# A change to a kernel

A Trainium2 kernel in raw Bass. Each change is traced through the code before it is run; then its result is given, and at the end why.

## The inputs

From the reference program:

~~~python
D_MODEL = 1024
BATCH = 1
SEQ = 256
DEPTH = 2
ATTN_HEADS = 8
ATTN_KV_HEADS = 2
ATTN_HEAD_DIM = D_MODEL // ATTN_HEADS
ATTN_WIDTH = ATTN_HEADS * ATTN_HEAD_DIM
ATTN_KV_WIDTH = ATTN_KV_HEADS * ATTN_HEAD_DIM
ATTN_ROT_DIM = ATTN_HEAD_DIM // 4
IDX_HEADS = 8
IDX_DIM = 64
IDX_ROT_DIM = IDX_DIM // 4
INDEX_TOPK = 256
Q_BLOCK = 128
ROPE_THETA = 500000.0
GDN_HEADS = 8
GDN_DK = 128
GDN_DV = 128
GDN_QK_WIDTH = GDN_HEADS * GDN_DK
GDN_WIDTH = GDN_HEADS * GDN_DV
GDN_QKV_WIDTH = 2 * GDN_QK_WIDTH + GDN_WIDTH
CONV_K = 4
CHUNK = 64
N_BRANCH = 2
NORM_EPS = 1e-6
IN_SPLITS = [
    ATTN_WIDTH,
    ATTN_KV_WIDTH,
    ATTN_KV_WIDTH,
    ATTN_WIDTH,
    IDX_HEADS * IDX_DIM,
    IDX_DIM,
    IDX_HEADS,
    GDN_QKV_WIDTH,
    GDN_WIDTH,
    GDN_HEADS,
    GDN_HEADS,
    N_BRANCH * D_MODEL,
]
IN_COLS = sum(IN_SPLITS)
IN_SPLIT_IDX = [sum(IN_SPLITS[:i + 1]) for i in range(len(IN_SPLITS) - 1)]
N_MIXERS = 4
HEADS_PER_GROUP = 4
NSA_HEADS = HEADS_PER_GROUP
def setup_inputs(seed=0):
    out = dict(first_inputs(seed))
    for name, value in second_inputs(seed + 1).items():
        if name != "x":
            out[name + "_2"] = value
    return out
def setup_inputs(seed=0):
    import zlib
    import numpy as np
    out = dict(_drawn_inputs(seed))
    spreads = {}
    factors = {'gdn_norm_gain': 2.714,
     'nsa_qk_gain_2': 4.113,
     'diff_qk_gain_2': 3.167,
     'gla_norm_2': 3.37,
     'hgrn_norm_2': 3.337,
     'ple_norm_2': 38.636,
     'diff_lambda_2': 4.219,
     'diff_norm_2': 5.619,
     'norm_ffn_2': 3.002}
    for name, (base, spread) in spreads.items():
        noise = np.random.default_rng([zlib.crc32(name.encode()), seed]).standard_normal(out[name].shape)
        drawn = base * np.exp(spread * noise) if base else spread * noise
        out[name] = __import__('jax').numpy.asarray(drawn.astype(out[name].dtype))
    for name, factor in factors.items():
        out[name] = (out[name] * factor).astype(out[name].dtype)
    return out
~~~

## The kernel

This version passes the check below. Parts that the changes do not touch are left out, as marked.

~~~python
import math
from contextlib import ExitStack
import numpy as np
import concourse.bass as bass
from concourse import mybir
P = 128
S = 256
T = S // P
D = 1024
KD = D // P
DEPTH = 2
F32 = mybir.dt.float32
# ... lines 13 to 34 left out
NE = 8
# ... lines 36 to 49 left out
def blocks_kernel(nc, A, out):
    ctx = ExitStack()
    with ctx:
        sems = {}
        def sem(name):
            if name not in sems:
                sems[name] = ctx.enter_context(nc.semaphore(name))
            return sems[name]
# ... lines 58 to 86 left out
        HT = ht_t[:, :].rearrange("p (k s) -> p k s", k=KD)
        xn_t = sb("xn", T * D)
# ... lines 89 to 159 left out
        RSTDT = scales_t[:, :]
        AREA = 22720
        area = sb("area", AREA)
        def view(a, n):
            assert a + n <= AREA
            return area[:, a:a + n]
        psum = ctx.enter_context(nc.psum_tensor("psum", [P, 8, 512], F32))
        PS = psum[:, :, :]
# ... lines 168 to 173 left out
            def do(self, ins):
                self.n += 1
                ins.then_inc(self.own, 1)
                self.eng.wait_ge(self.own, self.n)
            def after(self, ins, name):
                told[name] = told.get(name, 0) + 1
                self.eng.wait_ge(signal(name), reached(name, told[name]))
            def passing(self, ins, name):
                told[name] = told.get(name, 0) + 1
        BANK = {"ba": (2,), "qkv": (0, 2), "p1": (0,), "zb": (2, 0), "gate": (2, 0), "out": (2, 0), "out2": (0, 2),
                "pg": (0, 2), "pp": (8,), "ffn": (4, 6)}
        TILES, LOADS = [], []
        def half_view(n, shape):
            k, w = shape
            r = slot_of(n)
            return ring[:, r * HALF:r * HALF + k * w].rearrange("p (k w) -> p k w", k=k)
        def kview(w):
            return w.rearrange("(k p) n -> p k n", p=P)
        def tile(group, w, c0, n, evac, nk=KD):
            per = nk if nk * n <= HALF else nk // 2
            first = len(LOADS)
            for k in range(0, nk, per):
                LOADS.append(((per, n), [(None, kview(w)[:, k:k + per, c0:c0 + n])]))
            if group[0] in BANK:
                bank = BANK[group[0]][sum(1 for d in TILES if d["group"] == group) % len(BANK[group[0]])]
            else:
                bank = 2 * (len(TILES) % 2)
            TILES.append(dict(group=group, n=n, c0=c0, evac=evac, first=first, halves=nk // per, per=per, nk=nk,
                              end=len(LOADS), bank=bank))
# ... lines 203 to 205 left out
        def pair(group, w, evac):
            first = len(LOADS)
# ... lines 208 to 210 left out
            for i in range(2):
                bank = BANK[group[0]][i] if group[0] in BANK else 2 * (len(TILES) % 2)
# ... lines 213 to 215 left out
        def pieced(group, w, pieces, narrow=None):
            n = sum(b - a for a, b in pieces)
            per = KD if KD * n <= HALF else KD // 2
            first = len(LOADS)
            for k in range(0, KD, per):
                parts, c = [], 0
# ... lines 222 to 225 left out
            TILES.append(dict(group=group, n=n, c0=pieces[0][0], pieces=pieces, evac="act", first=first, halves=KD // per,
                              per=per, nk=KD, end=len(LOADS), narrow=narrow is not None,
                              bank=2 * (len(TILES) % 2) if narrow is None else narrow))
# ... lines 229 to 294 left out
        def evacuated(g):
            kind, (name, L) = TILES[g]["evac"], TILES[g]["group"]
            if name in ("out", "out2"):
                return "x_updated", {"out": (1, 3), "out2": (7, 13)}[name][L] + TILES[g]["c0"] // 512
            return "gemm_out_" + kind, sum(1 for d in TILES[:g + 1] if d["evac"] == kind and d["group"][0] not in ("out", "out2"))
# ... lines 300 to 304 left out
        def landed(eng, n):
            eng.wait_ge(sem(f"landed{slot_of(n)}"), LANDED[n])
        def used(n):
            return n + 1
        def gemm_begin(pe, g):
            before = [b for b in range(g) if TILES[b]["bank"] == TILES[g]["bank"]]
            if before:
                name, value = evacuated(before[-1])
                pe.wait_ge(sem(name), value)
        def gemm_steps(pe, gs, lhs, fresh=None, fine=False):
            for g in gs:
                d = TILES[g]
                gemm_begin(pe, g)
                for h in range(d["halves"]):
# ... lines 319 to 321 left out
                    for k in range(d["per"]):
# ... lines 323 to 330 left out
                        if fine or (k + 1) % max(1, d["per"] // 4) == 0:
                            if k == d["per"] - 1:
                                last.then_inc(sem("weights_used"), 1)
# ... lines 334 to 381 left out
        def bc(ap, shape):
            return ap.to_broadcast(shape)
# ... lines 384 to 399 left out
        def norm_act(s, n):
# ... lines 401 to 416 left out
            if n < DEPTH:
                s.eng.wait_ge(sem("unscaled_used"), unscaled_used(n, SPREAD_AT) + 1)
                s.after(nc.scalar.activation(RSTDT, SCALES, ACT.Copy).then_inc(sem("norm_scales_out"), 1), "norm_scales_out")
# ... lines 420 to 434 left out
        def gained_residual_dve(s, name, L, n, gain):
            for half, g in enumerate(group(name, L)):
                d = TILES[g]
                s.eng.wait_ge(sem("weights_used"), used(d["end"] - 1))
# ... lines 439 to 482 left out
        def scaled_dve(s, L):
            s.eng.wait_ge(sem("norm_scales_out"), L + 1)
            for k in range(KD):
                if k < KD - 1:
                    s.eng.wait_ge(sem("unscaled_used"), unscaled_used(L, k))
                else:
                    s.eng.wait_ge(sem("weights_used"), used(TILES[group("ba", L)[0]]["end"] - 1))
                ins = nc.vector.tensor_tensor(HT[:, k, :], HT[:, k, :], RSTDT, ALU.mult).then_inc(sem("ht_ready"), 1)
# ... lines 491 to 536 left out
        U = view(0, T * (QKV0)).rearrange("p (t c) -> p t c", t=T)
# ... lines 538 to 540 left out
        def proj1_pe(pe, L, p1):
            for g in group("ba", L):
# ... lines 543 to 546 left out
                for k in range(KD):
# ... lines 548 to 550 left out
                    last.then_inc(sem("unscaled_used" if k < KD - 1 else "weights_used"), 1)
# ... lines 552 to 557 left out
            def sums(hq):
                if L + hq == 0:
                    pe.wait_ge(sem("consts_ready"), 1)
                pe.wait_ge(sem("gdn_squares"), 2 * L + hq + 1)
                for b in range(4):
                    last = nc.tensor.matmul(PS[:, 4 + b, :], ONES, (SQ, RN)[hq][:, 512 * b:512 * b + 512],
                                            start=True, stop=True)
                last.then_inc(sem("gdn_sums"), 1)
            for i, g in enumerate(group("qkv", L)):
# ... lines 567 to 570 left out
                for j in range(4):
                    for k in range(KD):
# ... lines 573 to 579 left out
                        if j == 3 and k % 4 == 3:
                            last.then_inc(sem("weights_used"), 1)
# ... lines 582 to 597 left out
        def proj1_act(s, L, p1):
# ... lines 599 to 610 left out
            for g in group("ba", L):
                s.eng.wait_ge(sem("weights_used"), used(TILES[g]["end"] - 1))
# ... lines 613 to 627 left out
            for j, g in enumerate(group("qkv", L)):
                s.eng.wait_ge(sem("weights_used"), used(TILES[g]["end"] - 1))
                src = acc(g).rearrange("p b (j s) -> p (b j) s", j=2)
                s.after(nc.scalar.activation(XC[:, 4 * j:4 * j + 4, 3:3 + S], src, ACT.Copy).then_inc(sem("gemm_out_act"), 1), "gemm_out_act")
# ... lines 632 to 665 left out
        SG = [xn_t[:, 1024 * i:1024 * i + 1024].rearrange("p (t c) -> p t c", t=T) for i in range(2)]
        def woven_act(s, names, L):
            for name in names:
                for i, g in enumerate(group(name, L)):
# ... lines 670 to 672 left out
                    s.eng.wait_ge(sem("weights_used"), used(d["end"] - 1))
                    a, b = d["c0"], d["c0"] + d["n"]
                    if name == "p1":
                        parts = [(U[:, :, max(a, lo):min(b, hi)], max(a, lo), min(b, hi), f) for lo, hi, f in
                                 ((0, Z0, ACT.Copy), (Z0, QI0, ACT.Silu), (QI0, QKV0, ACT.Copy))
                                 if max(a, lo) < min(b, hi)]
                    elif name == "zb":
                        parts = [(P1B[:, :, a - ZB0:b - ZB0], a, b, ACT.Silu)]
                    else:
                        if i >= 2:
                            s.eng.wait_ge(sem("gated"), 4 * L + i - 1)
                        parts = [(SG[i % 2], a, b, ACT.Sigmoid)]
                    for dst, lo, hi, f in parts[:-1]:
                        s.do(nc.scalar.activation(dst, acc(g)[:, :, lo - a:hi - a], f))
                    dst, lo, hi, f = parts[-1]
# ... lines 688 to 690 left out
        def woven_dve(s, names, L):
            for name in names:
                for i, g in enumerate(group(name, L)):
                    for half in range(TILES[g]["halves"]):
# ... lines 695 to 698 left out
                        if name == "gate" and half == 1:
                            s.eng.wait_ge(sem("gemm_out_act"), evacuated(g)[1])
# ... lines 701 to 707 left out
        def rope_part(s, L, n):
            parts = {4: (0, 0), 5: (0, 1), 9: (1, 0), 10: (1, 1)}
            if n in parts:
# ... lines 711 to 713 left out
                s.eng.wait_ge(sem("gemm_out_act"), evacuated(group("p1", L)[3 * heads])[1])
# ... lines 715 to 727 left out
        def conv_dve(s, L, p1):
# ... lines 729 to 736 left out
            for j, g in enumerate(group("qkv", L)):
# ... lines 738 to 761 left out
                s.eng.wait_ge(sem("gemm_out_act"), evacuated(g)[1])
# ... lines 763 to 1241 left out
        def dsa_act(s, L, n0):
            yield
            for i, (a, b) in enumerate(((0, 8), (8, 15))):
                s.eng.wait_ge(sem("dsa_transposed"), 2 * L + i + 1)
                s.after(nc.scalar.activation(TT[:, a:b, :], banks(4, 4).rearrange("p (b s) -> p b s", b=8)[:, 0:b - a, :],
                                             ACT.Copy).then_inc(sem("dsa_TT"), 1), "dsa_TT")
# ... lines 1248 to 1306 left out
        def mix_pe(pe, name, L, k, n=None, rest=()):
            blocks = [(lambda t, j=j: MIX[:, t, j * P:(j + 1) * P]) for j in range(KD)]
            def half_product(g, h):
# ... lines 1310 to 1318 left out
                last.then_inc(sem("weights_used"), 1)
# ... lines 1320 to 1339 left out
        def residual_dve(s, name, L, n, gain):
            gs = group(name, L)
            for i, g in enumerate(gs):
                d = TILES[g]
                s.eng.wait_ge(sem("weights_used"), used(d["end"] - 1))
# ... lines 1345 to 1379 left out
        def u_pe(pe, L, fresh):
            gs = group("u", L)
# ... lines 1382 to 1385 left out
            pe.wait_ge(sem("gemm_out_act"), evacuated(gs[0])[1])
# ... lines 1387 to 1397 left out
            pe.wait_ge(sem("gemm_out_act"), evacuated(gs[1])[1])
# ... lines 1399 to 1404 left out
            pe.wait_ge(sem("gemm_out_act"), evacuated(gs[2])[1])
# ... lines 1406 to 1408 left out
        def u_out(s, g):
            d = TILES[g]
            s.eng.wait_ge(sem("weights_used"), used(d["end"] - 1))
# ... lines 1412 to 1420 left out
        def u_act(s, L):
            gs = group("u", L)
# ... lines 1423 to 1443 left out
            s.after(nc.scalar.activation(TT[:, 4, :], PS[:, 4, 0:S], ACT.Copy).then_inc(sem("m_TT"), 1), "m_TT")
# ... lines 1445 to 1447 left out
        def u_dve(s, L):
# ... lines 1449 to 1470 left out
            s.eng.wait_ge(sem("gemm_out_act"), evacuated(group("u", L)[-1])[1])
# ... lines 1472 to 1475 left out
        def fill_pe(pe, L):
            for g in group("fill", L):
# ... lines 1478 to 1481 left out
                for t in range(T):
                    for k in range(KD):
                        last = nc.tensor.matmul(acc(g)[:, t, :], ht_lhs(k, t), w[:, k, :], start=k == 0, stop=k == KD - 1)
                        if (t, k) == (T - 1, KD - 1):
                            last.then_inc(sem("weights_used"), 1)
# ... lines 1487 to 1551 left out
        def cmp_pe(pe, L):
# ... lines 1553 to 1556 left out
            for l in range(8):
                for q in range(4):
                    last = nc.tensor.matmul(PS[32 * q:32 * q + 32, 6, 0:256], CX[:, 8 * q + l, :],
                                            half_view(CMPW[L] + q, (8, 256))[:, l, :], start=l == 0, stop=l == 7)
                    if l == 7:
                        last.then_inc(sem("weights_used"), 1)
# ... lines 1563 to 1601 left out
        def cmp_act(s, L):
            s.eng.wait_ge(sem("weights_used"), used(CMPW[L] + 3))
            s.after(nc.scalar.activation(HSB, PS[:, 6, 0:256], ACT.Copy).then_inc(signal("cmp_part_out"), 1), "cmp_part_out")
# ... lines 1605 to 1622 left out
            s.after(nc.scalar.activation(KCT, PS[:, 6, 0:P], ACT.Copy).then_inc(signal("cmp_kT_out"), 1), "cmp_kT_out")
# ... lines 1624 to 1638 left out
            s.after(nc.scalar.activation(PCT, PS[:, 6, 0:2 * P].rearrange("p (t q) -> p t q", t=T), ACT.Copy).then_inc(signal("cmp_pT_out"), 1), "cmp_pT_out")
# ... lines 1640 to 1657 left out
        def cmp_dve(s, L):
# ... lines 1659 to 1680 left out
            s.after(nc.vector.tensor_tensor(c8, c8, bc(CMAX.unsqueeze(2), [P, 8, 32]), ALU.subtract).then_inc(signal("cmp_shifted"), 1), "cmp_shifted")
# ... lines 1682 to 1708 left out
        OUTS_OF = ((0, 0), (1, 1), (2, 2), (3, 4), (5, 6))
# ... lines 1710 to 1726 left out
        def attention_pe(pe, L):
            n, o = 2 * T + 7 * L, 2 * T + 5 * L
            for kind, i in ATTN_ORDER:
# ... lines 1730 to 1750 left out
                elif kind != "exp":
                    first, second = OUTS_OF[i]
                    c, family, t, which = SCORES_OF[first]
                    maps = len(score_maps(first))
# ... lines 1755 to 1763 left out
                    else:
                        pe.wait_ge(sem("at_PT"), o + i + 1)
                        if i == 3:
                            pe.wait_ge(sem("gemm_out_act"), evacuated(group("fill", L)[3])[1])
# ... lines 1768 to 1776 left out
        def attention_act(s, L):
            n, o = 2 * T + 7 * L, 2 * T + 5 * L
            for kind, i in ATTN_ORDER:
# ... lines 1780 to 1787 left out
                elif kind != "scores":
                    first, second = OUTS_OF[i]
                    c, family, t, which = SCORES_OF[first]
                    w = len(score_maps(first)) * (t + 1) * P
                    if kind == "turn":
                        s.eng.wait_ge(sem("at_transposed"), o + i + 1)
                        s.after(nc.scalar.activation(PT2[:, c, 0:w], banks(4 + 2 * c, 2)[:, 0:w], ACT.Copy)
                                .then_inc(sem("at_PT"), 1), "at_PT")
                yield
        def attention_dve(s, L):
            n, o = 2 * T + 7 * L, 2 * T + 5 * L
            for kind, i in ATTN_ORDER:
# ... lines 1800 to 1812 left out
                elif kind == "turn":
                    first, second = OUTS_OF[i]
                    c, family, t, which = SCORES_OF[first]
                    maps = len(score_maps(first))
                    if family == "nsa":
                        s.eng.wait_ge(sem("at_exp"), n + first + 1)
# ... lines 1819 to 1832 left out
                elif kind == "outs":
                    first, second = OUTS_OF[i]
                    c, family, t, which = SCORES_OF[first]
                    if family == "nsa":
                        s.eng.wait_ge(sem("m_gates"), 3 * L + 1)
                        s.eng.wait_ge(sem("at_out"), o + i + 1)
                        maps = len(score_maps(first))
# ... lines 1840 to 1898 left out
        GE = [v.rearrange("p (l s) -> p l s", l=8) for v in (view(16560, 8 * S), view(18608, 8 * S), xn_t[:, :])]
# ... lines 1900 to 1906 left out
        def sums(s, f):
            for t in range(T):
                ins = nc.vector.tensor_tensor_scan(BSUM[f][:, t * P:(t + 1) * P], ONES,
                                                   LOGF[:, f, t * P:(t + 1) * P], 0.0, ALU.mult, ALU.add)
                if (f, t) == (2, 1):
                    s.after(ins.then_inc(sem("hg_sums"), 1), "hg_sums")
                else:
                    s.do(ins)
        def gaps(s, eng, f, name):
            for l in range(8):
# ... lines 1917 to 1920 left out
                s.do(eng.tensor_tensor(e[:, :, 0, :], border, b[:, :, 0, :], ALU.subtract))
                if l < 7:
                    s.do(eng.tensor_tensor(e[:, :, 1, :], b[:, :, 1, :], border, ALU.subtract))
# ... lines 1924 to 1960 left out
        def gla_pe(pe, L):
            def out(u):
# ... lines 1963 to 1967 left out
                if u == 8:
                    pe.wait_ge(sem("gla_first_out"), L + 1)
                    pe.wait_ge(sem("gemm_out_act"), evacuated(group("fill", L)[2])[1])
                dst = PS[:, 3, (4 * t + h) * HD:(4 * t + h + 1) * HD]
                part = [slice(32 * b, 32 * b + 32) for b in range(4)]
# ... lines 1973 to 1982 left out
            for u in range(16):
# ... lines 1984 to 1986 left out
                r = slice(r0, r0 + w)
# ... lines 1988 to 1994 left out
                blk = [slice(t * P + 32 * b, t * P + 32 * b + 32) for b in range(4)]
                part = [slice(32 * b, 32 * b + 32) for b in range(4)]
# ... lines 1997 to 2017 left out
        def gla_act(s, L):
            for u in range(16):
                if u == 10:
                    s.eng.wait_ge(sem("gla_out"), 16 * L + 8)
                    s.after(nc.scalar.activation(MIX[:, :, 512:768], PS[:, 3, :].rearrange("p (t c) -> p t c", t=T),
                                                 ACT.Copy).then_inc(sem("gla_first_out"), 1), "gla_first_out")
# ... lines 2024 to 2027 left out
                s.after(nc.scalar.activation(PARTS[u % 3][:, 64:64 + n], PS[:, u % 2, 192:192 + n], ACT.Copy)
# ... lines 2029 to 2062 left out
        def post_dve(s, L):
            def by_head(c0, c1):
                return MIX[:, :, c0:c1].rearrange("p t (g d) -> p t g d", d=HD)
            for i, name in enumerate(("early", "late")):
# ... lines 2067 to 2074 left out
                    s.do(nc.vector.tensor_tensor(by_head(256, 512), by_head(256, 512), bc(st[:, :, 0:4].unsqueeze(3), [P, T, 4, HD]), ALU.mult))
                    s.after(nc.vector.tensor_tensor(by_head(256, 512), by_head(256, 512), gain(G12[:, L, 0, :], 4), ALU.mult)
                            .then_inc(sem("mix_ready"), 1), "mix_ready")
                    s.do(nc.vector.tensor_tensor(by_head(512, 768), by_head(512, 768), bc(st[:, :, 4:8].unsqueeze(3), [P, T, 4, HD]), ALU.mult))
                    s.eng.wait_ge(sem("gates_scaled"), 2 * L + 1)
                    s.do(nc.vector.tensor_tensor(MIX[:, :, 512:768], MIX[:, :, 512:768], U2[:, :, GOG0:GOG0 + 256], ALU.mult))
                else:
                    s.do(nc.vector.tensor_tensor(by_head(768, D), LATE, bc(st.unsqueeze(3), [P, T, 4, HD]), ALU.mult))
                    s.eng.wait_ge(sem("gates_scaled"), 2 * L + 2)
                    s.after(nc.vector.tensor_tensor(MIX[:, :, 768:D], MIX[:, :, 768:D], U2[:, :, ROG0:ROG0 + 256], ALU.mult)
                            .then_inc(sem("mix_ready"), 1), "mix_ready")
# ... lines 2086 to 2091 stand in the diff
            def columns(g, first):
                d = TILES[g]
                gemm_begin(pe, g)
                if first:
                    pe.wait_ge(sem("ht_ready"), fresh + 4)
                for h in range(2):
                    landed(pe, d["first"] + h)
                for j in range(4):
                    for k in range(KD):
                        if first and j == 0:
                            pe.wait_ge(sem("ht_ready"), fresh + k + 1)
                        last = nc.tensor.matmul(
                            acc(g)[:, j // 2, (j % 2) * S:(j % 2) * S + S],
                            half_view(d["first"] + k // 4, (4, 512))[:, k % 4, j * P:(j + 1) * P], HT[:, k, :],
                            start=k == 0, stop=k == KD - 1)
                        if j == 3 and k % 4 == 3:
                            last.then_inc(sem("weights_used"), 1)
                    if first and j == 0:
                        rstd_ready(pe, n)
                        for t in range(T):
# ... lines 2112 to 2120 stand in the diff
                    for t in range(T):
                        last = nc.tensor.matmul(PS[:, 2 * dh + t, :], HFT[:, 2 * i + k, t * P:(t + 1) * P],
                                                w[:, k, 512 * dh:512 * dh + 512], start=i + k == 0,
                                                stop=i == 13 and k == 1)
                return last
            pe.wait_ge(sem("norm_scales_out"), DEPTH + 1)
            for i in range(12):
                landed(pe, DOWN[L] + i)
                if i % 2 == 0:
                    pe.wait_ge(sem("gemm_out_dve"), evacuated(gs[i + 1])[1])
                down(i, 0)
                down(i, 1).then_inc(sem("weights_used"), 1)
            pe.wait_ge(sem("gemm_out_dve"), evacuated(gs[13])[1])
            ple_turn_pe(pe, L, 7)
            for i in (12, 13):
                landed(pe, DOWN[L] + i)
                last = down(i, 0)
            last.then_inc(sem("ffn_left"), 1)
            down(12, 1).then_inc(sem("weights_used"), 1)
            norm_pe(pe, n + 1, 0)
            down(13, 1).then_inc(sem("weights_used"), 1)
            pe.wait_ge(sem("ple_pT"), L + 1)
            ple_unit(pe, L, 0, 0, 7).then_inc(sem("ple_unit"), 1)
        def ffn_act(s, L, n):
# ... lines 2145 to 2169 stand in the diff
                else:
                    s.eng.wait_ge(sem("weights_used"), used(DOWN[L] + 13))
                xs = X[:, :, 512 * half:512 * half + 512]
                s.after(nc.vector.tensor_tensor(xs, xs, PS[:, 2 * half:2 * half + 2, :], ALU.add).then_inc(sem("x_updated"), 1), "x_updated")
                if half == 0:
                    unscaled_dve(s, n, gain, 0)
            s.eng.wait_ge(sem("ple_unit"), 1)
            s.after(nc.vector.tensor_copy(PR[:, 0, 0:512], PS[:, 7, :]).then_inc(sem("ple_out_dve"), 1), "ple_out_dve")
        PP = view(13704, T * PLE).rearrange("p (t c) -> p t c", t=T)
        PPT = view(13704 + 512, 2 * S).rearrange("p (k s) -> p k s", k=2)
# ... lines 2180 to 2182 left out
        def ple_turn_pe(pe, L, bank):
            pe.wait_ge(sem("ple_loaded"), 16 * (L + 1))
            transposes([(lambda t, j=j: PP[:, t, j * P:(j + 1) * P]) for j in range(2)], bank).then_inc(sem("ple_T"), 1)
        def ple_turn_act(s, L, bank):
            s.eng.wait_ge(sem("ple_T"), L + 1)
            s.after(nc.scalar.activation(PPT, PS[:, bank, :].rearrange("p (k s) -> p k s", k=2), ACT.Copy)
                    .then_inc(sem("ple_pT"), 1), "ple_pT")
        def ple_unit(pe, L, i, t, bank, c=0, w=512):
            n = TILES[group("pp", L)[i]]["first"]
            landed(pe, n)
            for k in range(2):
                last = nc.tensor.matmul(PS[:, bank, 0:w], PPT[:, k, t * P:(t + 1) * P],
                                        half_view(n, (2, 512))[:, k, c:c + w], start=k == 0, stop=k == 1)
            return last
        def ple_pe(pe, L, fresh):
            g0, g1 = group("pg", L)
            d = TILES[g1]
            if L == 0:
                ple_unit(pe, L, 0, 1, 3).then_inc(sem("weights_used"), 1)
# ... lines 2202 to 2205 left out
                ple_unit(pe, L, 1, 1, 7).then_inc(sem("weights_used"), 1)
            else:
# ... lines 2208 to 2210 left out
                gemm_begin(pe, g1)
                pe.wait_ge(sem("ple_out_act"), 4)
                for h in range(2):
                    landed(pe, d["first"] + h)
                for t in range(T):
                    for k in range(KD):
                        last = nc.tensor.matmul(PS[:, 2 + t, :], ht_lhs(k, t), half_view(d["first"] + k // 4, (4, 512))[:, k % 4, :],
                                                start=k == 0, stop=k == KD - 1)
                        if t == 1 and k % 4 == 3:
                            last.then_inc(sem("weights_used"), 1)
# ... lines 2221 to 2224 left out
        def ple_act(s, L):
            g0, g1 = group("pg", L)
            if L == 0:
                s.eng.wait_ge(sem("weights_used"), used(TILES[group("pp", L)[0]]["first"]))
                s.after(nc.scalar.activation(PR[:, 1, 0:512], PS[:, 3, :], ACT.Copy).then_inc(sem("ple_out_act"), 1), "ple_out_act")
            else:
                s.eng.wait_ge(sem("ple_unit"), 4)
                s.after(nc.scalar.activation(PR[:, 0, 512:1024], PS[:, 3, :], ACT.Copy).then_inc(sem("ple_out_act"), 1), "ple_out_act")
            s.eng.wait_ge(sem("weights_used"), used(TILES[g0]["end"] - 1))
# ... lines 2234 to 2239 left out
            if L == 0:
                s.eng.wait_ge(sem("weights_used"), used(TILES[g1]["end"] - 1))
                gate(g1, 512)
            else:
                s.eng.wait_ge(sem("ple_unit"), 5)
                s.after(nc.scalar.activation(SGP[:, 0, 512:1024], PS[:, 2, :], ACT.Sigmoid, scale=RSTD[:, 0:1]).then_inc(sem("ple_out_act"), 1), "ple_out_act")
                s.eng.wait_ge(sem("weights_used"), used(TILES[g1]["end"] - 1))
                s.after(nc.scalar.activation(SGP[:, 1, 512:1024], PS[:, 3, :], ACT.Sigmoid, scale=RSTD[:, 1:2]).then_inc(sem("ple_out_act"), 1), "ple_out_act")
        def ple_dve(s, L):
            def add(x, tmp, gate, product, name):
                s.do(nc.vector.tensor_tensor(tmp, gate, product, ALU.mult))
                s.after(nc.vector.tensor_tensor(x, x, tmp, ALU.add).then_inc(sem(name), 1), name)
            g0, g1 = group("pg", L)
            s.eng.wait_ge(sem("gemm_out_act"), evacuated(g0)[1])
            s.eng.wait_ge(sem("ple_out_act"), (1, 3)[L])
            add(X[:, :, 0:512], TMP, SGP[:, :, 0:512], PR[:, :, 0:512], ("x_updated", "out_ready")[L])
            if L == 0:
                s.eng.wait_ge(sem("gemm_out_act"), evacuated(g1)[1])
# ... lines 2258 to 2260 left out
                s.eng.wait_ge(sem("weights_used"), used(TILES[group("pp", L)[1]]["first"]))
                add(X[:, 1, 512:1024], TMP[:, 1, :], SGP[:, 1, 512:1024], PS[:, 7, :], "x_updated")
            else:
# ... lines 2264 to 2266 left out
                for c in range(2):
                    s.eng.wait_ge(sem("ple_unit"), 6 + c)
                    cols = slice(512 + 256 * c, 768 + 256 * c)
# ... lines 2270 to 2311 left out
        def expert_used(eng, r, e, j):
            if r == 0:
                eng.wait_ge(sem("weights_used"), e * PER_EXPERT + (MOE0 + j))
            else:
                eng.wait_ge(sem("o_used"), e * PER_EXPERT + (j + (r - 1) * NE * PER_EXPERT))
        PASS = dict(placed=1, weighed=1, placedT=2, PWT=2, PWE=NE + 1, YE=3 * NE + 3, YT=NE + 1, gather=NE + 1, XG=NE + 1,
                    scatter=2 * NE + 2, added=2 * NE + 2, gate=NE, up=NE, sg=2 * NE, h=2 * NE,
                    HT=2 * NE, down=2 * NE)
# ... lines 2320 to 2344 left out
        def route_dve(s):
# ... lines 2346 to 2356 left out
            s.after(nc.vector.tensor_tensor(EXPL, LOGX[:, :, 0:NE], bc(TOP[:, :, 0:1], [P, T, NE]), ALU.subtract).then_inc(signal("moe_shifted"), 1), "moe_shifted")
# ... lines 2358 to 2361 left out
        def normed_act(s):
            rstd_ready(s.eng, 7)
            for t in range(T):
                ins = nc.scalar.activation(XN[:, t, :], X[:, t, :], ACT.Copy, scale=RSTD[:, t:t + 1])
# ... lines 2366 to 2409 left out
        def used_up(ins, r, loads=1):
            ins.then_inc(sem(("weights_used", "o_used", "o_used")[r]), loads)
        def wide(pe, r, e, q, k0, k1, tokens):
            for k in range(k0, k1):
                for p in (1, 0) if (q, k) == (0, 0) else (0, 1):
# ... lines 2415 to 2417 left out
                    if (q, k) == (1, 0):
                        pe.wait_ge(ms("sg"), 2 * e + (p + 1) + past("sg", r))
# ... lines 2420 to 2445 left out
        def down(pe, r, e, i0, i1):
            for i in range(i0, i1):
                if i % 14 == 0:
                    pe.wait_ge(ms("HT"), 2 * e + (i // 14 + 1) + past("HT", r))
# ... lines 2450 to 2466 left out
        def first_pe(pe):
# ... lines 2468 to 2475 left out
            def scatter(g, t, bank=6):
                for dh in range(2):
                    last = nc.tensor.matmul(PS[:, bank + dh, :], PWG[:, g, t * P:(t + 1) * P],
# ... lines 2479 to 2536 left out
            ple_unit(pe, 1, 0, 1, 0).then_inc(sem("weights_used"), 1)
        def pass_pe(pe, r):
# ... lines 2539 to 2546 left out
            def scatter(t, bank=6):
                for dh in range(2):
                    last = nc.tensor.matmul(PS[:, bank + dh, :], PWE[0:CAP, t * P:(t + 1) * P],
# ... lines 2550 to 2587 left out
        def silu_act(act, r, e):
            for p in range(2):
# ... lines 2590 to 2593 left out
                nc.scalar.activation(HE[:, p], PS[:, 3 * p:3 * p + 3, 0:PIECE], ACT.Silu).then_inc(ms("sg"), 1)
        def rows_act(act, r, e):
            for b in range(BLOCKS):
# ... lines 2597 to 2600 left out
                nc.scalar.activation(YE[:, b, :], PS[:, b, 0:256], ACT.Copy).then_inc(ms("YE"), 1)
        def first_act(s):
# ... lines 2603 to 2620 left out
            s.after(nc.scalar.activation(PR[:, 0, 0:512], PS[:, 3, :], ACT.Copy).then_inc(sem("ple_out_act"), 1), "ple_out_act")
            root_table(s)
            count = busiest(act)
            act.wait_ge(sem("weights_used"), used(MOE1))
            s.after(nc.scalar.activation(PR[:, 1, 0:512], PS[:, 0, :], ACT.Copy).then_inc(sem("ple_out_act"), 1), "ple_out_act")
            return count
        def pass_act(s, r):
            act = s.eng
            for half in range(2):
                act.wait_ge(ms("placedT"), half + 1 + past("placedT", r))
                bank = 2 + 2 * half
                nc.scalar.activation(PWT[0:CAP, 4 * half:4 * half + 4],
                                     PS[0:CAP, bank:bank + 2, :].rearrange("p b c -> p (b c)")
                                     .rearrange("p (e s) -> p e s", e=NE // 2), ACT.Copy).then_inc(ms("PWT"), 1)
# ... lines 2635 to 2643 left out
        def inner_dve(dve, r, e, p):
# ... lines 2645 to 2648 left out
            dve.wait_ge(ms("sg"), 2 * e + (p + 1) + past("sg", r))
            nc.vector.tensor_tensor(HE[:, p], HE[:, p], PS[:, 3 * p:3 * p + 3, 0:PIECE], ALU.mult).then_inc(ms("h"), 1)
            dve.wait_ge(ms("h"), 2 * e + (p + 1) + past("h", r))
            nc.vector.transpose(HET[:, p].rearrange("p b n -> p (b n)"), HE[:, p].rearrange("p b n -> p (b n)")).then_inc(ms("HT"), 1)
        def first_dve(s):
# ... lines 2654 to 2662 left out
            def add(g, t, bank=6):
                dve.wait_ge(ms("scatter"), 2 * g + t + 1)
                nc.vector.tensor_tensor(X[:, t, :], X[:, t, :], banks(bank, 2), ALU.add).then_inc(ms("added"), 1)
# ... lines 2666 to 2699 left out
            def add(e, t):
                dve.wait_ge(ms("scatter"), scattered("scatter", r, e, t + 1))
                nc.vector.tensor_tensor(X[:, t, :], X[:, t, :], banks(6, 2), ALU.add).then_inc(ms("added"), 1)
# ... lines 2703 to 2730 left out
        def overflow(eng, body, count=None):
# ... lines 2732 to 2828 left out
        def setup_dve(s):
# ... lines 2830 to 2839 left out
            s.after(nc.vector.tensor_tensor(LBE[:, 2:4], lb[:, :, 1], LBM, ALU.subtract).then_inc(sem("setup_sums"), 1), "setup_sums")
# ... lines 2841 to 2864 left out
        def _(sp):
# ... lines 2866 to 2868 left out
            for n, load in enumerate(LOADS):
                if load is None:
                    if freed_before(n):
                        sp.wait_ge(sem("weights_used"), freed_before(n))
# ... lines 2873 to 2878 left out
                shape, parts = load
                if n >= RING:
                    sp.wait_ge(sem("weights_used"), freed_before(n))
                for j, src in parts:
# ... lines 2883 to 2887 left out
                    sp.dma_start(dst, src).then_inc(sem(f"landed{slot_of(n)}"), 16)
                if n == MOE1:
                    overflow(sp, lambda: (sp.wait_ge(sem("weights_used"), used(MOE1)), pass_loads(sp, 1), pass_loads(sp, 2)))
            rows_out = out.rearrange("b (t p) d -> p (b t) d", p=P)
            for i, (t0, t1, c0, c1) in enumerate(((0, 2, 0, 512), (0, 1, 512, 1024), (1, 2, 512, 768), (1, 2, 768, 1024))):
                sp.wait_ge(sem("out_ready"), i + 1)
                sp.dma_start(rows_out[:, t0:t1, c0:c1], X[:, t0:t1, c0:c1]).then_inc(sem("out_written"), 16)
# ... lines 2895 to 3069 left out
~~~

## The check

Each version is built for the chip and then run in the instruction-level simulator with its race detector on. The run must end, and the outputs must be finite and agree with the reference within bounds. A version can fail by a data race, a semaphore race, a deadlock, NaN or inf, wrong values, a read of memory that it has not written, or a refusal by the build. The simulator fills memory that was never written with NaN and refuses most reads of bytes that still belong to an earlier tile. The race detector takes semaphore waits and drains, with what follows from them, as order. Queue order serves between TensorE's matmuls and transposes, except in the row-tile case below; on another engine it does not order a compute instruction's write after an earlier compute instruction's read, whatever the distance. It also counts as data races, when nothing orders them, two engines on one PSUM bank and 32-partition quadrant, reads included; two matmuls from different row tiles of one tiling mode into one bank and quadrant; and two Pool instructions in which different Q7 cores both read or both write the same 16 partitions, the cores being counted from each operand's start partition. A wait on an engine's compute instruction covers its earlier compute instructions. Most reads of SBUF or PSUM bytes last written under another tensor's name are refused, padding included.

## Change 1, to the kernel above

~~~diff
--- before.py
+++ after.py
@@ -2086,6 +2086,23 @@
                 yield
         HFT = view(0, (FF // P) * S).rearrange("p (k s) -> p k s", s=S)
         SGF = [view(7168 + 1024 * i, 1024).rearrange("p (j s) -> p j s", j=4) for i in range(2)]
+        HSC = xn_t[:, :].rearrange("p (k s) -> p k s", k=KD)
+        WSUM = [[view(a + 1024 * i, 1024).rearrange("p (k c) -> p k c", k=4) for i in range(4)] for a in (9216, 14728)]
+        HSUM = [view(18824 + 512 * i, 512).rearrange("p (k s) -> p k s", k=4) for i in range(4)]
+        FPART = [[view(20872 + 768 * i + 256 * j, 256).rearrange("p (j s) -> p j s", j=2) for j in range(3)] for i in range(2)]
+        IN0, IN1, TOK0, TOK1 = slice(0, 256), slice(256, 512), slice(0, P), slice(P, S)
+        def kept_by_scalar(i):
+            return 1 + 3 * (i // 2 - 1) + (1 if i % 2 == 0 else 3)
+        def gated_by_scalar(f):
+            return 1 + 3 * (f - 1) + 2 if f > 0 else 1
+        def read_by_vector(i, n):
+            return 2 + 3 * (i - 2) + n - (1 if i > 12 else 0)
+        def summed_by_vector(i):
+            return i - 1 if i < 4 else 2 + 3 * (i - 3)
+        def ffn_halves(g):
+            return [half_view(TILES[g]["first"] + h, (4, 512)) for h in range(2)]
+        def ffn_parts(i):
+            return [PS[:, 4 * (i % 2) + q, 0:256].rearrange("p (j s) -> p j s", j=2) for q in range(4)]
         def ffn_pe(pe, L, n):
             gs = group("ffn", L)
             fresh = fresh_from(n)
@@ -2112,9 +2129,38 @@
                             last = nc.tensor.matmul(SCALES[:, t * P:(t + 1) * P], bc(RSTD[:, t:t + 1], [P, P]), IDENT,
                                                     start=True, stop=True)
                         last.then_inc(sem("unscaled_used"), 1)
-            for f in range(7):
-                columns(gs[2 * f], f == 0)
-                columns(gs[2 * f + 1], False)
+            columns(gs[0], True)
+            columns(gs[1], False)
+            def product(out, w, h):
+                for j in range(2):
+                    for k in range(4):
+                        last = nc.tensor.matmul(out[:, j, :], w[:, k, j * P:(j + 1) * P], h[:, k, :],
+                                                start=k == 0, stop=k == 3)
+                return last
+            def seven(i):
+                g = gs[i]
+                d = TILES[g]
+                lo, hi = ffn_halves(g)
+                s1, s2, s3, s4 = WSUM[i % 2]
+                t1, t2, t3, t4 = HSUM
+                a, b, c, e = ffn_parts(i)
+                gemm_begin(pe, g)
+                for h in range(2):
+                    landed(pe, d["first"] + h)
+                product(a, lo[:, :, IN0], HSC[:, 0:4, TOK0]).then_inc(sem("ffn_product"), 1)
+                pe.wait_ge(sem("ffn_by_vector"), summed_by_vector(i))
+                product(b, s2, t2).then_inc(sem("ffn_product"), 1)
+                product(c, s1, t1).then_inc(sem("ffn_product"), 1)
+                product(e, s3, t3).then_inc(sem("ffn_product"), 1)
+                pe.wait_ge(sem("ffn_by_scalar"), kept_by_scalar(i))
+                product(a, hi[:, :, IN0], HSC[:, 4:8, TOK0]).then_inc(sem("ffn_product"), 1)
+                pe.wait_ge(sem("ffn_by_vector"), read_by_vector(i, 1))
+                product(b, s4, HSC[:, 4:8, TOK1]).then_inc(sem("weights_used"), 1)
+                pe.wait_ge(sem("ffn_by_vector"), read_by_vector(i, 2))
+                product(c, hi[:, :, IN1], t4).then_inc(sem("weights_used"), 1)
+            pe.wait_ge(sem("ffn_by_vector"), summed_by_vector(2))
+            for i in range(2, 14):
+                seven(i)
             def down(i, dh):
                 w = half_view(DOWN[L] + i, (2, D))
                 for k in range(2):
@@ -2145,25 +2191,78 @@
             gs = group("ffn", L)
             s.eng.wait_ge(sem("unscaled_used"), KD * DEPTH + 1)
             s.after(nc.scalar.activation(RSTDT, SCALES, ACT.Copy).then_inc(sem("norm_scales_out"), 1), "norm_scales_out")
-            for f in range(7):
-                s.eng.wait_ge(sem("gemm_out_dve"), evacuated(gs[2 * f])[1])
-                s.after(nc.scalar.activation(SGF[f % 2], SGF[f % 2], ACT.Silu).then_inc(sem("ffn_gated"), 1), "ffn_gated")
+            s.eng.wait_ge(sem("gemm_out_dve"), evacuated(gs[0])[1])
+            s.after(nc.scalar.activation(SGF[0], SGF[0], ACT.Silu).then_inc(sem("ffn_by_scalar"), 1), "ffn_by_scalar")
+            for i in range(2, 14):
+                f, parts = i // 2, ffn_parts(i)
+                s.eng.wait_ge(sem("ffn_product"), 5 * (i - 2) + 1)
+                if i > 3:
+                    s.eng.wait_ge(sem("gemm_out_dve"), evacuated(gs[i - 2])[1])
+                s.after(nc.scalar.activation(FPART[i % 2][0], parts[0], ACT.Copy).then_inc(sem("ffn_by_scalar"), 1), "ffn_by_scalar")
+                if i % 2 == 0:
+                    s.eng.wait_ge(sem("gemm_out_dve"), evacuated(gs[i])[1])
+                    s.after(nc.scalar.activation(SGF[f % 2], SGF[f % 2], ACT.Silu).then_inc(sem("ffn_by_scalar"), 1), "ffn_by_scalar")
             ple_turn_act(s, L, 7)
         def ffn_dve(s, L, n, gain):
             gs = group("ffn", L)
             scales = bc(RSTDT.unsqueeze(1), [P, 4, S])
             def columns(g):
                 return acc(g).rearrange("p b (j s) -> p (b j) s", j=2)
+            add = nc.vector.tensor_tensor
+            def sums(i):
+                if i > 3:
+                    s.eng.wait_ge(sem("weights_used"), used(TILES[gs[i - 2]]["first"]))
+                for h in range(2):
+                    landed(s.eng, TILES[gs[i]]["first"] + h)
+                lo, hi = ffn_halves(gs[i])
+                s1, s2, s3, s4 = WSUM[i % 2]
+                s.do(add(s1, lo[:, :, IN1], hi[:, :, IN1], ALU.add))
+                s.do(add(s2, s1, lo[:, :, IN0], ALU.subtract))
+                s.do(add(s3, lo[:, :, IN0], lo[:, :, IN1], ALU.subtract))
+                s.after(add(s4, hi[:, :, IN0], s2, ALU.subtract).then_inc(sem("ffn_by_vector"), 1), "ffn_by_vector")
+            def quarters(i, out):
+                kept, both, three = FPART[i % 2]
+                a, b, c, e = ffn_parts(i)
+                s.eng.wait_ge(sem("ffn_by_scalar"), kept_by_scalar(i))
+                s.eng.wait_ge(sem("ffn_product"), 5 * (i - 2) + 2)
+                s.after(add(both, b, kept, ALU.add).then_inc(sem("ffn_by_vector"), 1), "ffn_by_vector")
+                s.eng.wait_ge(sem("ffn_product"), 5 * (i - 2) + 3)
+                s.after(add(three, c, both, ALU.add).then_inc(sem("ffn_by_vector"), 1), "ffn_by_vector")
+                s.eng.wait_ge(sem("ffn_product"), 5 * (i - 2) + 4)
+                s.do(add(both, e, both, ALU.add))
+                s.do(add(out[:, 2:4, TOK1], e, three, ALU.add))
+                s.eng.wait_ge(sem("ffn_product"), 5 * (i - 2) + 5)
+                s.do(add(out[:, 0:2, TOK0], a, kept, ALU.add))
+                s.eng.wait_ge(sem("weights_used"), used(TILES[gs[i]]["first"]))
+                s.do(add(out[:, 0:2, TOK1], b, three, ALU.add))
+                s.eng.wait_ge(sem("weights_used"), used(TILES[gs[i]]["end"] - 1))
+                return add(out[:, 2:4, TOK0], c, both, ALU.add)
             s.eng.wait_ge(sem("norm_scales_out"), DEPTH + 1)
-            for f in range(7):
-                s.eng.wait_ge(sem("weights_used"), used(TILES[gs[2 * f]]["end"] - 1))
-                s.after(nc.vector.tensor_tensor(SGF[f % 2], columns(gs[2 * f]), scales, ALU.mult)
-                        .then_inc(sem("gemm_out_dve"), 1), "gemm_out_dve")
-                s.eng.wait_ge(sem("ffn_gated"), f + 1)
-                s.do(nc.vector.tensor_tensor(SGF[f % 2], SGF[f % 2], scales, ALU.mult))
-                s.eng.wait_ge(sem("weights_used"), used(TILES[gs[2 * f + 1]]["end"] - 1))
-                s.after(nc.vector.tensor_tensor(HFT[:, 4 * f:4 * f + 4, :], columns(gs[2 * f + 1]), SGF[f % 2], ALU.mult)
-                        .then_inc(sem("gemm_out_dve"), 1), "gemm_out_dve")
+            s.do(add(HSC, HT, bc(RSTDT.unsqueeze(1), [P, KD, S]), ALU.mult))
+            t1, t2, t3, t4 = HSUM
+            s.do(add(t1, HSC[:, 0:4, TOK1], HSC[:, 0:4, TOK0], ALU.subtract))
+            s.do(add(t2, HSC[:, 4:8, TOK1], t1, ALU.subtract))
+            s.do(add(t3, HSC[:, 4:8, TOK1], HSC[:, 0:4, TOK1], ALU.subtract))
+            s.do(add(t4, HSC[:, 4:8, TOK0], t2, ALU.subtract))
+            s.eng.wait_ge(sem("weights_used"), used(TILES[gs[0]]["end"] - 1))
+            s.after(add(SGF[0], columns(gs[0]), scales, ALU.mult).then_inc(sem("gemm_out_dve"), 1), "gemm_out_dve")
+            sums(2)
+            s.eng.wait_ge(sem("ffn_by_scalar"), gated_by_scalar(0))
+            s.do(add(SGF[0], SGF[0], scales, ALU.mult))
+            sums(3)
+            s.eng.wait_ge(sem("weights_used"), used(TILES[gs[1]]["end"] - 1))
+            s.after(add(HFT[:, 0:4, :], columns(gs[1]), SGF[0], ALU.mult).then_inc(sem("gemm_out_dve"), 1), "gemm_out_dve")
+            for i in range(2, 14):
+                f = i // 2
+                out = SGF[f % 2] if i % 2 == 0 else HFT[:, 4 * f:4 * f + 4, :]
+                last = quarters(i, out)
+                if i % 2:
+                    s.do(last)
+                    s.eng.wait_ge(sem("ffn_by_scalar"), gated_by_scalar(f))
+                    last = add(out, out, SGF[f % 2], ALU.mult)
+                s.after(last.then_inc(sem("gemm_out_dve"), 1), "gemm_out_dve")
+                if i + 2 < 14:
+                    sums(i + 2)
             for half in range(2):
                 if half == 0:
                     s.eng.wait_ge(sem("ffn_left"), 1)
~~~

### Trace

1. Hunks in the diff's order.
 - Hunk 1: `HSC` over `xn_t`; `WSUM`, `HSUM`, `FPART` over `area`; index helpers; `ffn_parts(i)` on banks `4*(i%2)+q`.
 - Hunk 2: PE keeps `columns` for gs[0] and gs[1], and runs `seven(i)` for i=2..13, with `ffn_product`, `ffn_by_vector`, `ffn_by_scalar`, `weights_used`.
 - Hunk 3, ACT: Silu on gs[0], then for each i a copy of `parts[0]` into `FPART[i%2][0]`, and a Silu on even i. `ffn_gated` goes.
 - Hunk 3, DVE: builds `HSC`, T sums and W sums, then `quarters`; `landed` is now awaited on DVE.

2. Space. `HFT` is 28·256 = 7168 elements, 0..7168. `SGF` runs to 9216. `WSUM[0]` is 9216..13312. `PP` and `PPT` hold 13704..14728. `WSUM[1]` is 14728..18824, `HSUM` 18824..20872, `FPART` 20872..22408, against `AREA = 22720`. No overlap. `HSC` is 8·256 = 2048 = `T * D`. PP's early DMA stays outside the new views.

3. Is the algebra right? With A11=lo/IN0, A12=hi/IN0, A21=lo/IN1, A22=hi/IN1 and B from `HSC`: s1=A21+A22, s2=s1−A11, s3=A11−A21, s4=A12−s2; t1=B12−B11, t2=B22−t1, t3=B22−B12, t4=B21−t2.
 - Products: a=A11·B11, b=s2·t2, c=s1·t1, e=s3·t3; later a=A12·B21, b=s4·B22, c=A22·t4.
 - `hi[:, :, IN0]` meets `HSC[:, 4:8, TOK0]`, which is A12·B21.
 - `both`=U2, `three`=U2+P5, then `both`=U2+P7. C22=e+three, C11=a+kept, C12=b+three. C21=c+both, with t4 negated so that the plus sign is correct. This is the Winograd form.
 - `three` is taken before `both` is overwritten. Scale: `HSC` already carries `RSTDT`, so tiles 2..13 rightly drop `scales`; tiles 0 and 1 keep one factor each.

4. `ffn_by_vector` counts. sums(2)→1, sums(3)→2. Trip i=2: both 3, three 4, sums(4) 5. Trip i=3: 6, 7, sums(5) 8. Trips 2..11 each add three, so 32 after i=11; i=12 gives 33, 34; i=13 gives 35, 36.
 - `read_by_vector(2,1)`=3, (3,2)=7, (12,1)=33, (13,1)=2+33+1−1=35, (13,2)=36.
 - `summed_by_vector`: 1, 2, 5, 8, and 32 for i=13. All agree.

5. `ffn_by_scalar` counts. gs[0] Silu 1; i=2 copy 2, Silu 3; i=3 copy 4; i=4 copy 5, Silu 6. `kept_by_scalar(2,3,4)` = 2, 4, 5; `gated_by_scalar(1,2)` = 3, 6; i=13 gives 1+15+3=19, and the total is 1+3·6=19. `ffn_product` rises by five per tile: a, b, c, e, second a. The second b and c raise `weights_used` twice, matching `halves` = 2.

6. Banks. Does i=2, on banks 0..3, hit an older reader, the left-out bank of `SCALES` included? `pe.wait_ge(sem("ffn_by_vector"), summed_by_vector(2))` follows DVE's wait on `norm_scales_out`, itself raised by ACT's copy of `SCALES`, so earlier ACT and DVE reads are ordered. i=3 writes banks 4..7: `gemm_begin` on bank 6 waits for gs[1]'s evacuation, and gs[0]'s came earlier on DVE. i=4 writes 0..3 after gs[2]'s evacuation; DVE had awaited ACT's bank-0 read through `kept_by_scalar`.

7. Within a tile. The second a waits for ACT's copy, the second b for `both`, the second c for `three`; DVE's reads of e overlap only writes to other banks. DVE reads a, b and c again after product 5, `used(first)` and `used(end-1)`. Each sits in its own bank, so the PSUM collision rule on the Trainium skill's page "PSUM — Partial Sum Buffer" is met.
 - That page also says `first_mm` clears bits and not data. j=0 is finished when j=1 starts in the same bank, so j=0's sums stay.

8. Does `down` into banks 0..3 race with DVE on tile 12? `down(0, ...)` itself waits only for gs[1]. However tile 13's last product waited for 36, a DVE increment issued after tile 12's final, awaited read. Closed. `ple_turn_pe` on bank 7 still follows gs[13]'s evacuation.

9. Ring slots. DVE reads lo and hi after `landed`. The slot is freed by `weights_used`, raised after PE waited for `summed_by_vector(i)`, so the next DMA follows DVE's read; no later increment of that landed semaphore can stand in for the awaited one. `WSUM[i%2]` is rewritten only after `used(first)` of i−2, and s4 is the last of its four used. `FPART[i%2][0]` is rewritten by ACT after gs[i−2]'s evacuation.

10. `HSC` reads `HT`. Is DVE's own write ordered? PE waits `ht_ready` for every k, then raises `unscaled_used` after SCALES; ACT waits for it and raises `norm_scales_out`; DVE waits for that. The same chain orders earlier PE and ACT uses of `xn_t` and the area. The new views have writers under the same names before their first read.

11. Deadlock. DVE needs gs[4] landed after finishing i=2, before gs[3] is consumed: loads up to base+9 with base+5 used, so a ring of four halves suffices. `RING` is in left-out lines. ACT's Silu at i=2 waits for gs[2]'s evacuation, which needs only its copy already made. PE i=3 then gets copy 4. At the end nothing waits beyond 19, 36 or 60. No cycle appears.

12. Operand rules. Each DVE add takes at most one PSUM input; all start at partition 0; shapes are [P,2,128] or [P,4,256], and [P,8,256] for `HSC`. The dtypes of `area`, `xn_t` and ring come from left-out lines; `HFT` in the area already meets ring weights in `down`.

13. Weighing. No count, bank or byte conflict was found. The riskiest new access is `down` reusing banks 0..3 after tile 12, closed by `pe.wait_ge(sem("ffn_by_vector"), read_by_vector(i, 2))` at i=13. Residual doubt lies in left-out lines (ring depth, dtypes, Pool work in the area). The forecast is a pass.

Verdict before the run: it passes the check (chance of passing: 84 in 100).

### Result

The version passed the check. It also gave the right result on a Trainium2 chip.

## Why change 1 passed

A near version failed with a data race:

~~~text
PsumBankConflict: PSUM bank conflict (core 0): Activation READ(psum) and the earlier PE WRITE(psum) both use PSUM bank 4, partitions 0-31, and nothing orders them: the earlier instruction is PE instruction #3935 and engine Activation is only synchronized with PE instructions through #3934.
Prior Instruction I-12543 :  PE Matmult wait:S[ffn_by_vector]>=1 out=[dt.float32@psum_set+2304:[[4096, 128], [1, 128]]] in=[dt.float32@area_set+19336:[[22720, 128], [1, 128]], dt.float32@area_set+10240:[[22720, 128], [1, 128]]] start_tensor_calc=False stop_tensor_calc=False tile_size=(128, 128) tile_position=(0, 0) 
[cut]
~~~

From that version to this one (the hunks that bear on the fault; 3 others are left out):

~~~diff
--- before.py
+++ after.py
@@ -2093,16 +2093,15 @@
         IN0, IN1, TOK0, TOK1 = slice(0, 256), slice(256, 512), slice(0, P), slice(P, S)
         def kept_by_scalar(i):
-            return 1 + 5 * (i // 2 - 1) + (1 if i % 2 == 0 else 5)
-        def gated_by_scalar(f, n=3):
-            return 1 + (5 * (f - 1) + 1 + n if f > 0 else 0)
+            return 1 + 3 * (i // 2 - 1) + (1 if i % 2 == 0 else 3)
+        def gated_by_scalar(f):
+            return 1 + 3 * (f - 1) + 2 if f > 0 else 1
         def read_by_vector(i, n):
-            return 2 + 3 * (i - 2) + n
+            return 2 + 3 * (i - 2) + n - (1 if i > 12 else 0)
         def summed_by_vector(i):
             return i - 1 if i < 4 else 2 + 3 * (i - 3)
         def ffn_halves(g):
             return [half_view(TILES[g]["first"] + h, (4, 512)) for h in range(2)]
-        def ffn_parts(g):
-            return [PS[:, TILES[g]["bank"] + i // 2, 256 * (i % 2):256 * (i % 2) + 256].rearrange("p (j s) -> p j s", j=2)
-                    for i in range(4)]
+        def ffn_parts(i):
+            return [PS[:, 4 * (i % 2) + q, 0:256].rearrange("p (j s) -> p j s", j=2) for q in range(4)]
         def ffn_pe(pe, L, n):
             gs = group("ffn", L)
@@ -2145,21 +2144,19 @@
                 s1, s2, s3, s4 = WSUM[i % 2]
                 t1, t2, t3, t4 = HSUM
-                a, b, c, e = ffn_parts(g)
+                a, b, c, e = ffn_parts(i)
                 gemm_begin(pe, g)
-                if i % 2 == 0:
-                    pe.wait_ge(sem("ffn_by_scalar"), gated_by_scalar(i // 2 - 1, 1))
                 for h in range(2):
                     landed(pe, d["first"] + h)
-                product(a, lo[:, :, IN0], HSC[:, 0:4, TOK0], True, False).then_inc(sem("ffn_product"), 1)
+                product(a, lo[:, :, IN0], HSC[:, 0:4, TOK0]).then_inc(sem("ffn_product"), 1)
                 pe.wait_ge(sem("ffn_by_vector"), summed_by_vector(i))
-                product(b, s2, t2, False, True).then_inc(sem("ffn_product"), 1)
-                product(c, s1, t1, True, False).then_inc(sem("ffn_product"), 1)
-                product(e, s3, t3, False, False).then_inc(sem("ffn_product"), 1)
+                product(b, s2, t2).then_inc(sem("ffn_product"), 1)
+                product(c, s1, t1).then_inc(sem("ffn_product"), 1)
+                product(e, s3, t3).then_inc(sem("ffn_product"), 1)
                 pe.wait_ge(sem("ffn_by_scalar"), kept_by_scalar(i))
-                product(a, hi[:, :, IN0], HSC[:, 4:8, TOK0], False, True).then_inc(sem("ffn_product"), 1)
+                product(a, hi[:, :, IN0], HSC[:, 4:8, TOK0]).then_inc(sem("ffn_product"), 1)
                 pe.wait_ge(sem("ffn_by_vector"), read_by_vector(i, 1))
-                product(c, s4, HSC[:, 4:8, TOK1], False, True).then_inc(sem("weights_used"), 1)
+                product(b, s4, HSC[:, 4:8, TOK1]).then_inc(sem("weights_used"), 1)
                 pe.wait_ge(sem("ffn_by_vector"), read_by_vector(i, 2))
-                product(e, hi[:, :, IN1], t4, False, True).then_inc(sem("weights_used"), 1)
+                product(c, hi[:, :, IN1], t4).then_inc(sem("weights_used"), 1)
             pe.wait_ge(sem("ffn_by_vector"), summed_by_vector(2))
             for i in range(2, 14):
@@ -2198,5 +2195,5 @@
             s.after(nc.scalar.activation(SGF[0], SGF[0], ACT.Silu).then_inc(sem("ffn_by_scalar"), 1), "ffn_by_scalar")
             for i in range(2, 14):
-                f, parts = i // 2, ffn_parts(gs[i])
+                f, parts = i // 2, ffn_parts(i)
                 s.eng.wait_ge(sem("ffn_product"), 5 * (i - 2) + 1)
                 if i > 3:
@@ -2230,14 +2221,21 @@
                 s.do(add(s3, lo[:, :, IN0], lo[:, :, IN1], ALU.subtract))
                 s.after(add(s4, hi[:, :, IN0], s2, ALU.subtract).then_inc(sem("ffn_by_vector"), 1), "ffn_by_vector")
-            def early(i, out):
+            def quarters(i, out):
                 kept, both, three = FPART[i % 2]
-                a, b, c, e = ffn_parts(gs[i])
+                a, b, c, e = ffn_parts(i)
                 s.eng.wait_ge(sem("ffn_by_scalar"), kept_by_scalar(i))
                 s.eng.wait_ge(sem("ffn_product"), 5 * (i - 2) + 2)
-                s.do(add(both, b, kept, ALU.add))
+                s.after(add(both, b, kept, ALU.add).then_inc(sem("ffn_by_vector"), 1), "ffn_by_vector")
                 s.eng.wait_ge(sem("ffn_product"), 5 * (i - 2) + 3)
                 s.after(add(three, c, both, ALU.add).then_inc(sem("ffn_by_vector"), 1), "ffn_by_vector")
                 s.eng.wait_ge(sem("ffn_product"), 5 * (i - 2) + 4)
-                s.after(add(out[:, 2:4, TOK1], e, three, ALU.add).then_inc(sem("ffn_by_vector"), 1), "ffn_by_vector")
+                s.do(add(both, e, both, ALU.add))
+                s.do(add(out[:, 2:4, TOK1], e, three, ALU.add))
+                s.eng.wait_ge(sem("ffn_product"), 5 * (i - 2) + 5)
+                s.do(add(out[:, 0:2, TOK0], a, kept, ALU.add))
+                s.eng.wait_ge(sem("weights_used"), used(TILES[gs[i]]["first"]))
+                s.do(add(out[:, 0:2, TOK1], b, three, ALU.add))
+                s.eng.wait_ge(sem("weights_used"), used(TILES[gs[i]]["end"] - 1))
+                return add(out[:, 2:4, TOK0], c, both, ALU.add)
             s.eng.wait_ge(sem("norm_scales_out"), DEPTH + 1)
             s.do(add(HSC, HT, bc(RSTDT.unsqueeze(1), [P, KD, S]), ALU.mult))
~~~

The easiest break is ACT's copy of `parts[0]` meeting PE's next product. Of PE's products for that tile, ACT waits only for the one that brings `ffn_product` to `5 * (i - 2) + 1`, while PE goes on to `product(b, s2, t2)` after `summed_by_vector(i)`; nothing orders those two. They are safe because `ffn_parts(i)` returns `PS[:, 4 * (i % 2) + q, 0:256]`: for i=2, a is in bank 0 and b in bank 1.

The near version packed two parts per bank, `TILES[g]["bank"] + i // 2` with column `256 * (i % 2)`. Its message fits i=2 exactly. The output `psum_set+2304` is 4·512+256, b in bank 4. The operands `area_set+19336` = 18824+512 and `area_set+10240` = 9216+1024 are t2 and s2, and the wait is `S[ffn_by_vector]>=1`. The ACT read is therefore very likely the copy of a from bank 4; the message names its engine and bank, not its instruction.

The deciding rule is in the message and in the Trainium skill's PSUM page: two engines on one bank and 32-partition quadrant need ordering, even at disjoint columns. The page reports a hardware error for such an overlap, so the near version's hazard is real on trn2; no chip run of the near version is shown.

The trace in hindsight. The forecast was right. Step 7 decided it with "Each sits in its own bank", though it never set ACT's first read of a against product b, the pair that failed in the near version; step 13 named `down` as the riskiest access instead.

Step 12 is false in "shapes are [P,2,128] or [P,4,256], and [P,8,256]": the t sums, such as `HSC[:, 0:4, TOK1]`, are [P,4,128], which is equally legal.

The counts 19, 36 and 60 recount correctly. The `- (1 if i > 12 else 0)` in step 4 matters: without it, i=13 would wait for 37 when DVE reaches only 36, a hang. The near version's `read_by_vector` lacks the term, but whether it would hang there rests on its DVE loop, which is not printed.

Steps 6, 11 and 12 rested on left-out lines for earlier bank readers, ring depth and dtypes; the pass settles those for this build.

To carry over. When a matmul's output is split into parts that another engine reads while later parts are still being written, compute each part's bank and check every reader against the next write in that bank, not only against writes to the same columns.
